# A change to a kernel

A Trainium2 kernel in raw Bass. Each change is traced through the code before it is run; then its result is given, and at the end why.

## The inputs

From the reference program:

~~~python
D_MODEL = 1024
BATCH = 1
SEQ = 1024
DEPTH = 1
GRID_W = 64
CTX_LEN = 256
MLSTM_HEADS = 4
MLSTM_DH = 128
MLSTM_W = MLSTM_HEADS * MLSTM_DH
MLSTM_CHUNK = 64
QK_CONV = 3
N_GATES = 4 * MLSTM_HEADS
ATTN_HEADS = 8
KV_HEADS = 2
ATTN_DH = 64
ATTN_W = ATTN_HEADS * ATTN_DH
KV_W = KV_HEADS * ATTN_DH
GQA_GROUP = ATTN_HEADS // KV_HEADS
WINDOW = 128
ATTN_BLOCK = 128
ROPE_BASE = 10000.0
ROPE_AXIS_PAIRS = ATTN_DH // 4
MIX_W = MLSTM_W + ATTN_W
IN_SPLITS = (2 * MLSTM_W, 3 * MLSTM_W, 4 * MLSTM_W, 4 * MLSTM_W + N_GATES,
             4 * MLSTM_W + N_GATES + ATTN_W, 4 * MLSTM_W + N_GATES + ATTN_W + KV_W)
IN_COLS = 4 * MLSTM_W + N_GATES + ATTN_W + 2 * KV_W
D_FF = 2816
FFN_CONV = 3
EPS = 1e-6
POOL_WINDOWS = (2, 4, 8, 16)
POOL_GROUP = D_MODEL // 8
POOL_WIDTH = len(POOL_WINDOWS) * POOL_GROUP
DIL_PAIRS = ((128, 1), (512, 4), (2048, 16))
DIL_HEADS_PER_GROUP = 4
DIL_HEADS = len(DIL_PAIRS) * DIL_HEADS_PER_GROUP
DIL_HEAD_DIM = 64
REL_BUCKETS = 32
def setup_inputs(seed=0):
    out = dict(first_inputs(seed))
    for name, value in second_inputs(seed + 1).items():
        if name != "x":
            out[name + "_2"] = value
    return out
def setup_inputs(seed=0):
    import zlib
    import numpy as np
    out = dict(_drawn_inputs(seed))
    spreads = {}
    factors = {'ctx': 2.746,
     'norm_mix': 8.0,
     'norm_ffn': 7.132,
     'qk_conv_b': 64.0,
     'mlstm_norm': 8.0,
     'attn_sink': 8.0,
     'ffn_conv_b': 8.0,
     'attn_norm_g_2': 4.157,
     'pool_scale_2': 6.547,
     's5_a_re_2': 64.0,
     's5_a_im_2': 28.352,
     's5_log_dt_2': 30.144,
     's5_b_re_2': 40.448,
     's5_b_im_2': 39.688,
     's5_c_re_2': 40.776,
     's5_c_im_2': 39.776,
     'ffn_norm_g_2': 13.094,
     'final_norm_g_2': 8.019,
     'rel_bias_2': 3.092}
    for name, (base, spread) in spreads.items():
        noise = np.random.default_rng([zlib.crc32(name.encode()), seed]).standard_normal(out[name].shape)
        drawn = base * np.exp(spread * noise) if base else spread * noise
        out[name] = jnp.asarray(drawn.astype(out[name].dtype))
    for name, factor in factors.items():
        out[name] = (out[name] * factor).astype(out[name].dtype)
    return out
~~~

## The kernel

This version passes the check below. Parts that the changes do not touch are left out, as marked.

~~~python
from contextlib import ExitStack
import numpy as np
import concourse.bass as bass
from concourse import mybir
F32 = mybir.dt.float32
F32R = mybir.dt.float32r
ALU = mybir.AluOpType
ACT = mybir.ActivationFunctionType
AX = mybir.AxisListType
P = 128
D = 1024
DK = D // P
T = 1024
TC = 256
TA = T + TC
NB = T // P
NBA = TA // P
# ... lines 18 to 22 left out
MH, AH, KVH, GRP = 4, 8, 2, 4
OFF_QK, OFF_V, OFF_O, OFF_G, OFF_QA, OFF_KA, OFF_VA = 0, 1024, 1536, 2048, 2064, 2576, 2704
NG = 16
MLSTM_TILES = list(range(MH, 2 * MH)) + list(range(MH))
# ... lines 27 to 31 left out
HALVES = [(0, BANK), (BANK, BANK)]
XCHUNKS = HALVES + [(T, TC)]
class Count:
    def __init__(self, sem):
        self.sem, self.base = sem, 0
class Chain:
    def __init__(self, sem):
        self.sem, self.eng, self.base, self.n = sem, None, 0, 0
    def on(self, eng):
        self.eng = eng
        return self
# ... lines 43 to 61 left out
        self.ps = ctx.enter_context(nc.psum_tensor("ps", [P, 8, BANK], F32))
# ... lines 63 to 70 left out
    def sem(self, name):
        sem = self.nc.alloc_semaphore(name=name)
        if not self.lasting:
            self.stage_sems.append(sem)
        return sem
# ... lines 76 to 79 left out
    def sb(self, name, shape, ctx=None, dtype=F32):
        self.names[name] = self.names.get(name, 0) + 1
        if self.names[name] > 1:
            name = f"{name}_{self.names[name]}"
        return (ctx or self.ctx).enter_context(self.nc.sbuf_tensor(name, shape, dtype))
# ... lines 85 to 189 left out
def build(nc, io):
    with ExitStack() as ctx:
        c = Core(nc, ctx)
        c.io = io
        c.eps = c.sb("eps", [P, 16])
        xT = c.sb("xT", [P, DK, T])
        c.x_at = nc.sbuf_base - 4 * DK * T
        ident, ones = c.sb("ident", [P, P]), c.sb("ones", [P, P])
        ada = c.sb("ada", [P, 48, 2])
        c.ones = ones
        c.vec = c.sb("vec", [P, 3, P])
# ... lines 201 to 204 left out
        x_saved = nc.dram_tensor("x_saved0", (P, DK, T), F32, kind="Internal").ap()
        mix_saved = nc.dram_tensor("mix_saved", (P, DK, T), F32, kind="Internal").ap()
        with ExitStack() as s1:
            at = nc.sbuf_base
            h_hi, h_lo = split_pair(c, "h", [P, DK, TA], s1)
            h = nc.alloc_sbuf_tensor_at("h_plain", [P, DK, TA], F32, offset=at + 4 * DK * TA)
            late = nc.alloc_sbuf_tensor_at("h_late", [P, 2, DK * TA], F32, offset=at)
            opening(c, io, xT, ident, ones, ada, gains, gainx, h, h_hi, h_lo, x_saved, s5)
            c.end_stage()
# ... lines 214 to 223 stand in the diff
            xn, h = pair_at(c, "xn", HID_AT), pair_at(c, "h", H_AT)
            kept = nc.dram_tensor("hid_kept", (P, FK // 2, 7, BANK), F32, kind="Internal").ap()
            down = []
            up1 = seven_products(c, io, "up1", io["w_up"][0], h, xT, ada[:, 24:32, 0], (Z_AT, c.x_at), kept,
                                 c.vec[:, 1, 32:32 + 4 * FK].rearrange("p (j f) -> p j f", j=4), down)
# ... lines 229 to 233 left out
            down1, ahead, xn_saved, finish = seven_down(
# ... lines 235 to 241 left out
def opening(c, io, xT, ident, ones, ada, gains, gainx, h, h_hi, h_lo, x_saved, s5):
# ... lines 243 to 246 left out
    with ExitStack() as tmp:
# ... lines 248 to 251 left out
        stage = io_rows[:, 2 * D:4 * D].rearrange("p (s k t) -> p s k t", s=2, k=DK)
# ... lines 253 to 261 left out
        acc = c.ps[:, 5, 0:96].rearrange("p (m j) -> p m j", j=2)
# ... lines 263 to 265 left out
        vec_loaded, vec_turned, vec_ready, sc_ready, cleared, picked, dt_ready = (
# ... lines 267 to 275 left out
        conv = [io["qk_conv_w"][0].rearrange("j n -> (j n)"), io["qk_conv_b"][0], io["ffn_conv_w"][0].rearrange("j n -> (j n)"), io["ffn_conv_b"][0]]
# ... lines 277 to 543 left out
class TileStream:
    def __init__(self, c, name, jobs, hi, lo, bank, bufs, per=3):
        self.per, self.products = per, 3 * DK // per
        self.c, self.jobs, self.hi, self.lo, self.bank = c, jobs, hi, lo, bank
# ... lines 548 to 550 left out
        self.hi_made, self.made, self.acc, self.turned, self.taken = (
            c.sem(f"{name}_{n}") for n in ("hi_made", "made", "acc", "turned", "taken"))
        self.emptied = [c.sem(f"{name}_emptied{s}") for s in range(2)]
        self.chunks, self.first, self.pieces = [], [], [0]
        for i, (loads, chunks, put, turn) in enumerate(jobs):
# ... lines 556 to 567 left out
        for q, (i, ci, at, size) in enumerate(self.chunks):
# ... lines 569 to 571 left out
        self.slots = per * (len(self.chunks) + 2)
    def slot_after(self, i):
        return self.per * self.first[i + 1] + 1
    def wait_job(self, eng, i):
        for par in range(2):
            n = sum(1 for q in range(self.first[i + 1]) if q % 2 == par)
            if n:
                eng.wait_ge(self.emptied[par], n)
    def tile_of(self, slot):
        q, j = divmod(slot, self.per)
        late = 2 * self.per // 3
# ... lines 583 to 589 stand in the diff
                cols = view.shape[2]
                sp.dma_start(self.raw[:, n % 3, :].rearrange("p (k n) -> p k n", k=4)[:, :, at:at + cols],
                             view[:, 4 * kh:4 * kh + 4, :]).then_inc(self.loaded[n % 3], 16)
        def next_load(n):
            if n + 3 < self.halves:
                sp.wait_ge(self.made, n + 1)
                load(n + 3)
        for n in range(min(3, self.halves)):
# ... lines 598 to 609 stand in the diff
            pool.wait_ge(self.loaded[n % 3], self.loads_to[n + 1][n % 3])
            if i >= 2:
                pool.wait_ge(self.acc, self.first[i - 1])
            part = slice(4 * kh * P, 4 * kh * P + 4 * P)
            nc.gpsimd.tensor_copy(self.w_hi[:, i % 2, part], self.raw[:, n % 3, :]).then_inc(self.hi_made, 1)
            pool.wait_ge(self.hi_made, n + 1)
            nc.gpsimd.tensor_tensor(self.w_lo[:, i % 2, part], self.raw[:, n % 3, :], self.w_hi[:, i % 2, part].bitcast(F32),
# ... lines 617 to 622 stand in the diff
                make(n)
            yield
    def pe(self, pe):
        nc, ps = self.c.nc, self.c.ps
        for slot in range(self.slots):
            q, j = divmod(slot, self.per)
            if q < len(self.chunks):
                i, ci, at, size = self.chunks[q]
# ... lines 631 to 644 left out
    def turn(self, pe, q):
        i, ci, at, size = self.chunks[q]
        bank, ident, stage, place = self.jobs[i][3]
# ... lines 648 to 653 left out
    def empty(self, eng, mine, slot):
        q, j = divmod(slot, self.per)
        if j == 0 and 0 < q <= len(self.chunks):
            i, ci, at, size = self.chunks[q - 1]
            if (ci == 0) == mine:
                eng.wait_ge(self.acc, q)
                self.jobs[i][2](eng, ci, at, size, self.c.ps[:, self.bank + (q - 1) % 2, 0:size]).then_inc(self.emptied[(q - 1) % 2], 1)
        if j == 0 and q - 2 in self.turn_no and (self.turn_no[q - 2] % 2 == 0) == mine:
            i, ci, at, size = self.chunks[q - 2]
            bank, ident, stage, place = self.jobs[i][3]
            eng.wait_ge(self.turned, self.turn_no[q - 2] + 1)
            place(eng, at // P, size // P, self.c.ps[:, bank, 0:size].rearrange("p (b e) -> p b e", e=P)).then_inc(self.taken, 1)
    def dve(self, dve):
        for slot in range(self.slots):
            self.empty(self.c.nc.vector, True, slot)
            yield
    def act(self, act):
        for slot in range(self.slots):
            self.empty(self.c.nc.scalar, False, slot)
            yield
def woven_by(order, *sides):
    for n in order:
        next(sides[n], None)
    for side in sides:
        for _ in side:
            pass
def mlstm_jobs(io):
    w_in = io["w_in"][0].rearrange("(k p) n -> p k n", p=P)
# ... lines 682 to 690 stand in the diff
        flat = scratch[:, :, :].rearrange("p k t -> p (k t)")
# ... lines 692 to 698 stand in the diff
        mask, sink = c.sb("band", [P, W], tmp), c.sb("sink", [P, AH], tmp)
        lg = c.sb("lg", [P, 2, 2, W + TC + 1], tmp)
        st = c.sb("st", [P, 4, 3, 2], tmp)
        pt = c.sb("pt", [P, 2, 2, 5, P], tmp)
        y = c.sb("y", [P, 2, P], tmp)
        A, C, TR = 2, 4, 6
# ... lines 705 to 713 stand in the diff
            def put(eng, ci, at, size, acc):
                if m:
                    eng.wait_ge(roped, m)
                if m == 1:
                    eng.wait_ge(st_.turned, 3)
                if m == 0 and ci == 2:
                    c.act.on(nc.scalar)(nc.scalar.mul(kT[0:64, 0, T:TA], acc[0:64], 0.125))
                    return nc.scalar.mul(kT[64:128, 1, T:TA], acc[64:128], 0.125)
                dst = stage[:, at:at + size]
                return eng.tensor_copy(dst, acc) if eng is nc.vector else eng.copy(dst, acc)
            return put
        def values_put(eng, ci, at, size, acc):
            eng.wait_ge(roped, 1)
            dst = stage[:, at:at + size]
            return eng.tensor_copy(dst, acc) if eng is nc.vector else eng.copy(dst, acc)
        def values_take(eng, b, n, acc):
# ... lines 730 to 747 stand in the diff
            if u in ROPE_AT:
                plan.append(("rope", 2 + ROPE_AT.index(u)))
        plan += [("o", N - 1), ("t", N)]
        order = [0] * st_.slot_after(0) + [1] + [0] * (st_.slot_after(2) - st_.slot_after(0)) + [1]
# ... lines 752 to 757 left out
        def side_pe(pe):
            def rotate(m):
                st_.wait_job(pe, ROPE_JOB[m])
                if m == 0:
                    pe.wait_ge(consts, 64)
                if m:
                    pe.wait_ge(roped, m)
                if units_before(m):
                    pe.wait_ge(band_read, units_before(m))
# ... lines 767 to 841 left out
        def side_dve(dve):
# ... lines 843 to 893 left out
        def side_act(act):
            step = c.act.on(act)
            def context(u):
# ... lines 897 to 899 left out
                if u >= 2:
                    act.wait_ge(t_ready, u - 1)
                nc.scalar.copy(lg[:, s, :, bw:bw + TC], c.ps[:, C:C + 2, 0:TC]).then_inc(ctx_read, 1)
            def exps(u):
                lo, hi, off = band(units[u][0])
                bw, s = hi - lo, u % 2
                act.wait_ge(max_ready, u + 1)
                if u >= 4:
                    act.wait_ge(y_scaled, u - 3)
# ... lines 909 to 911 left out
                last.then_inc(exp_ready, 1)
            def turned(u):
                nk = (band(units[u][0])[1] - band(units[u][0])[0]) // P + 2
                act.wait_ge(t_ready, u + 1)
                if u >= 2:
                    act.wait_ge(pv_ready, u - 1)
                to = pt[:, u % 2].rearrange("p h x q -> p (h x q)")
                if nk == 5:
                    nc.scalar.copy(to[:, 2 * BANK:2 * BANK + 2 * P], c.ps[:, C, TC:TC + 2 * P]).then_inc(t_c0, 1)
                else:
                    act.nop().then_inc(t_c0, 1)
                nc.scalar.copy(to[:, BANK:2 * BANK], c.ps[:, TR + 1, :]).then_inc(t_act, 1)
# ... lines 924 to 934 stand in the diff
                        context(u)
                    if u == 0:
                        exps(0)
                elif kind == "o":
                    if u + 2 < N:
                        exps(u + 2)
                elif kind == "t":
                    if u:
# ... lines 943 to 952 stand in the diff
                    sp.dma_start(swap[:, :], io["k_swap"]).then_inc(consts, 16)
                    sp.dma_start(rope[:, :, :], io["k_rope"]).then_inc(consts, 16)
                    sp.dma_start(mask[:, :], io["k_band"]).then_inc(consts, 16)
                    sp.dma_start(sink[:, :], bass.AP(io["attn_sink"].tensor, 0, [[0, P], [1, AH]])).then_inc(consts, 16)
                if kind == "rope" and u == 1:
                    sp.wait_ge(roped, 1)
                    st_.wait_job(sp, 0)
                    sp.dma_start(kT[64:128, 0, :], kT[0:64, 0, :]).then_inc(dup, 16)
                    sp.dma_start(kT[0:64, 1, :], kT[64:128, 1, :]).then_inc(dup, 16)
# ... lines 962 to 1008 stand in the diff
    floor = c.sb("floor", [P, 2, NB, MH], s2)
    decay = c.sb("decay", [P, MH, 2, NBA], s2)
# ... lines 1011 to 1029 stand in the diff
                    to = slice(0, TC)
                elif d:
                    to = slice(TA - at - size, TA - at)
                else:
                    to = slice(TC + at, TC + at + size)
                a, b = dst[rows_of(d), to], rev(acc[32 * x:32 * x + MH, :], d)
                last = eng.tensor_copy(a, b) if eng is nc.vector else eng.copy(a, b)
# ... lines 1037 to 1057 stand in the diff
            def place(eng, b, n, acc):
                dst = v[:, b:b + n, m, 0:P]
# ... lines 1060 to 1097 stand in the diff
        def gates_dve(dve):
            step = c.dve.on(dve)
            st.wait_job(dve, 0)
            dve.wait_ge(consts, 96)
            step(nc.vector.tensor_scalar(lf[:, :], lf[:, :], gb[:, 1:2], None, ALU.add))
            dve.nop().then_inc(soft_wanted, 1)
# ... lines 1104 to 1107 left out
            dve.wait_ge(soft_ready, 1)
# ... lines 1109 to 1159 left out
            dve.nop().then_inc(u_ready, 1)
# ... lines 1161 to 1163 left out
            dve.wait_ge(decay_ready, 1)
            for d in range(2):
                step(nc.vector.tensor_copy(decay[:, :, d, :], c.ps[:, DEC + d, 0:MH * NBA].rearrange("p (h j) -> p h j", h=MH)))
            dve.wait_ge(cols_ready, 1)
# ... lines 1168 to 1170 left out
        def gates_act(act):
            step = c.act.on(act)
            act.wait_ge(soft_wanted, 1)
            step(nc.scalar.activation(C[:, :], lf[:, :], ACT.Abs))
# ... lines 1175 to 1181 stand in the diff
            step(nc.scalar.activation(fall[:, :], fall[:, :], ACT.Exp))
            act.nop().then_inc(e_ready, 1)
            for _ in range(7):
                yield
            act.wait_ge(cols_ready, 1)
# ... lines 1187 to 1192 left out
        def gates_pe(pe):
            for _ in range(29):
                yield
            pe.wait_ge(e_ready, 1)
            pe.wait_ge(consts, 96)
            for h in range(MH):
                for d in range(2):
                    last = nc.tensor.matmul(c.ps[:, DEC + d, h * NBA:(h + 1) * NBA], sel[rows_of(d), h, :],
                                            fall[rows_of(d), :], start=True, stop=True)
            last.then_inc(decay_ready, 1)
            pe.wait_ge(u_ready, 1)
            for b in range(NBA):
                for w, src in enumerate((lf, C)):
                    last = nc.tensor.transpose(c.ps[:, KEY + w, b * R:(b + 1) * R], src[:, b * P:(b + 1) * P], ident[0:R, 0:R])
                if b < NB:
                    last = nc.tensor.transpose(c.ps[:, LOW, b * R:(b + 1) * R], lows[:, b * P:(b + 1) * P], ident[64:64 + R, 64:64 + R])
            last.then_inc(cols_ready, 1)
# ... lines 1210 to 1217 stand in the diff
            pool.nop().then_inc(cleared, 1)
# ... lines 1219 to 1225 stand in the diff
                        for w in range(2):
# ... lines 1227 to 1232 stand in the diff
            def _(pool):
                pool_first(pool)
                for _ in ahead[1]:
# ... lines 1236 to 1248 stand in the diff
    return [c.sb(f"{name}_{n}", shape, ctx, F32R) for n in ("hi", "lo")]
class Programs:
# ... lines 1251 to 1254 left out
    def __init__(self, load, split, bank, early, vector=None):
        self.load, self.split, self.bank, self.early, self.vector = load, split, bank, early, vector
# ... lines 1257 to 1278 left out
def product_norm(c, name, w, k_tiles, src, x, gate, first, bufs, h, gain, shift=None, outer=None, save=None, other=None, ahead=None, in_place=False, kept=None, lead=None, follow=None):
# ... lines 1280 to 1283 left out
    late = [DK - 1] if outer is None else [DK - 2, DK - 1]
# ... lines 1285 to 1294 left out
        c.sem(f"{name}_{n}") for n in ("first", "hi", "lo", "used", "summed", "taken", "squared", "added", "mean", "mean_read",
                                       "r", "scaled", "rounded"))
# ... lines 1297 to 1301 left out
    order = lambda half: [(k + DK // 2 * (half if in_place else 0)) % DK for k in range(DK)]
    split = lambda half: order(half)[0:DK // 2] if in_place and half else order(half)
# ... lines 1304 to 1357 left out
        step = c.act.on(act)
# ... lines 1359 to 1409 left out
        step = c.dve.on(dve)
# ... lines 1411 to 1488 left out
        for _ in work:
# ... lines 1490 to 1492 left out
        for n, _ in enumerate(tiles(1)):
# ... lines 1494 to 1498 left out
        step = c.pool.on(pool)
# ... lines 1500 to 1569 left out
    put = lambda n, shape, kind, where: nc.alloc_sbuf_tensor_at(f"{name}_{n}", shape, kind, offset=where)
# ... lines 1571 to 1575 left out
    put = lambda n, kind, where: c.nc.alloc_sbuf_tensor_at(f"{name}_{n}", [P, DK, T], kind, offset=where)
# ... lines 1577 to 1583 left out
    put = lambda n, shape, kind, where: nc.alloc_sbuf_tensor_at(f"{name}_{n}", shape, kind, offset=where)
# ... lines 1585 to 1616 left out
        at = sorted((weight(u), RAW + u % S))
# ... lines 1618 to 1655 left out
        step = c.act.on(act)
# ... lines 1657 to 1711 left out
        step = c.dve.on(dve)
# ... lines 1713 to 1828 left out
        for _ in work:
# ... lines 1830 to 1841 left out
        for _ in tiles(1):
            pass
    def gpsimd(pool):
        step = c.pool.on(pool)
# ... lines 1846 to 1913 left out
    put = lambda n, shape, kind, where: nc.alloc_sbuf_tensor_at(f"{name}_{n}", shape, kind, offset=where)
# ... lines 1915 to 1927 left out
    tap = put("tap", [P, 2, T], F32, free_at + 16 * T)
# ... lines 1929 to 1933 left out
    order = [(0, 0), (0, 1), (1, 0), (1, 1)] + [(t, i) for t in range(FK) for i in range(2 if t < 2 else 0, N)]
    place = {step: e for e, step in enumerate(order)}
    stored, sums_stored = ([c.sem(f"{name}_{n}{s}") for s in range(2)] for n in ("stored", "sums_stored"))
# ... lines 1937 to 1952 left out
        e, _ = entry(t, i)
# ... lines 1954 to 1956 left out
        at = tile_of(t) * P + part * FF
# ... lines 1958 to 1983 left out
        _, s = entry(t, i)
# ... lines 1985 to 1995 left out
        dst = source(t, i)
        slot_free(dve, t, i)
        if which in (1, 2):
# ... lines 1999 to 2003 left out
        for which in range(4):
# ... lines 2005 to 2205 left out
    at, views = 0, []
# ... lines 2207 to 2211 left out
def mlstm_chunks(c, late, qkT, v, negC, carry, keyw, floor, decay, sel, mgain, ident, saved):
# ... lines 2213 to 2224 left out
    with ExitStack() as tmp:
        ktok, hsum, mask, sq = carve(late[:, 0], [NBA * 512, NB * 512, 2 * P, 512])
        mixT = carve(late[:, 1], [DK * T])[0].rearrange("p (k t) -> p k t", k=DK)
# ... lines 2228 to 2234 left out
        st = c.sb("ml_st", [P, 2, 2, MH, E1], tmp)
# ... lines 2236 to 2247 left out
        O, C = wide(4), wide(6)
# ... lines 2249 to 2500 left out
    out2, _, _ = product_norm(c, "out2", io["w_out_2"][0], DK, xT, x2, None, (x2, saved[1]),
                              product_buffers(c, "out2", (HID_AT, HID_AT + 8 * D, H_AT + 8 * DK * T)), h, lambda k: gains[:, 4, k:k + 1],
                              save=(x2, saved[2]), in_place=True, lead=lead, follow=up2)
    down2, _, _, _ = seven_down(c, "down2", io["w_down_2"][0], xT, None, (xT, saved[2]), None,
                             lambda k: gains[:, 5, k:k + 1], None, None, None, kept, up2.lead)
    down.append(down2)
    in_one_block(c.nc, (merged, out2, up2, down2, turn_out(c, io, xT, ident, down2)))
def turn_out(c, io, xT, ident, down):
    nc = c.nc
    SLOTS, EARLY = 4, NB // 2
    rows = nc.alloc_sbuf_tensor_at("out_rows", [P, SLOTS, D], F32, offset=H_AT)
    turned, dve_copied, act_copied = c.sem("out_turned"), c.sem("out_dve"), c.sem("out_act")
    stored = [c.sem(f"out_stored{s}") for s in range(SLOTS)]
# ... lines 2514 to 2551 left out
    def __init__(self, c, name, jobs, hi, lo, turn_bank, ctx, at=None):
        self.c, self.jobs, self.hi, self.lo, self.turn_bank = c, jobs, hi, lo, turn_bank
# ... lines 2554 to 2560 left out
        self.stage = c.sb("stage", [P, T], ctx) if turn_bank is not None and ctx is not None else None
# ... lines 2562 to 2565 left out
        self.acc = [c.sem(f"{name}_acc{h}") for h in range(2)]
# ... lines 2567 to 2571 left out
        self.slots = 3 * (self.units + 2)
    def wait_job(self, eng, i):
        for h in range(2):
            eng.wait_ge(self.emptied[h], i + 1)
        if self.turn_no[i] is not None:
            eng.wait_ge(self.taken, 2 * self.turn_no[i] + 2)
    def sp(self, sp):
        def load(n):
            i, kh = divmod(n, 2)
            sp.dma_start(self.raw[:, n % 3, :].rearrange("p (k n) -> p k n", k=4),
                         self.jobs[i][0][:, 4 * kh:4 * kh + 4, :]).then_inc(self.loaded[n % 3], 16)
        for n in range(3):
            load(n)
        for n in range(self.units + 2):
            if n + 3 < self.units:
                sp.wait_ge(self.made, n + 1)
                load(n + 3)
            for j in range(3):
                yield
    def pool(self, pool):
        nc = self.c.nc
        def halves(n):
            pool.wait_ge(self.loaded[n % 3], 16 * (n // 3 + 1))
            if n >= 2:
                pool.wait_ge(self.used if n % 2 == 0 else self.acc[1], n // 2)
            nc.gpsimd.tensor_copy(self.w_hi[:, n % 2, :], self.raw[:, n % 3, :]).then_inc(self.hi_made, 1)
            pool.wait_ge(self.hi_made, n + 1)
            nc.gpsimd.tensor_tensor(self.w_lo[:, n % 2, :], self.raw[:, n % 3, :], self.w_hi[:, n % 2, :].bitcast(F32),
                                    ALU.subtract).then_inc(self.made, 1)
        halves(0)
        for n in range(self.units + 2):
            if n + 1 < self.units:
                halves(n + 1)
            for j in range(3):
                yield
    def pe(self, pe):
        nc, ps = self.c.nc, self.c.ps
# ... lines 2609 to 2648 left out
        view, put, turns, place = self.jobs[i]
        eng.wait_ge(self.acc[half], i + 1)
        acc = self.c.ps[:, half, :]
# ... lines 2652 to 2664 left out
    def dve(self, dve):
        for n in range(self.units + 2):
            yield
            yield
            if n % 2:
                self.empty(self.c.nc.vector, (n - 1) // 2, 0)
            else:
                self.take(self.c.nc.vector, n // 2 - 1, 0)
            yield
    def act(self, act):
        for n in range(self.units + 2):
            if n % 2 == 0:
                self.empty(self.c.nc.scalar, n // 2 - 1, 1)
            yield
            if n % 2:
                self.take(self.c.nc.scalar, (n - 3) // 2, 1)
            yield
            yield
# ... lines 2683 to 2686 left out
        for _ in rest:
            pass
def spread(n_stream, n_side):
    order, taken = [], 0
# ... lines 2691 to 2699 left out
    jobs = [job(O_POOL + g * P, None) for g in range(len(POOLS))]
    for g in DIL_ORDER:
        at = O_DIL + g * 256
        jobs += [job(col, None) for col in (at, at + P, at + 768, at + 768 + P)] + [job(at + 1536 + m * P, True) for m in range(2)]
    return jobs + [job(O_SB + 1024 + h * P, True) for h in range(4)] + [job(O_SB + h * P, None) for h in (0, 1, 4, 5)]
def pool_and_dilated(c, io, st, ahead, yT, spare, ident, s2):
    nc = c.nc
    G = len(POOLS)
    ROW = DH * DE + DH
    ORDER = DIL_ORDER
    scratch = nc.dram_tensor("dil_scratch", (2, T, ROW), F32, kind="Internal").ap()
# ... lines 2711 to 2729 left out
    S0, TR, OB = 3, 5, 7
# ... lines 2731 to 2738 left out
    def to_tile(dst, scale=None):
        def put(eng, half, acc):
            dst_half = dst[:, half * BANK:(half + 1) * BANK]
            if eng is nc.vector:
                return eng.tensor_copy(dst_half, acc) if scale is None else eng.tensor_scalar(dst_half, acc, scale, None, ALU.mult)
            return eng.copy(dst_half, acc) if scale is None else eng.mul(dst_half, acc, scale)
# ... lines 2745 to 2750 left out
    def after(sem, count, fn):
        def wrapped(eng, *rest):
            eng.wait_ge(sem, count)
            return fn(eng, *rest)
        return wrapped
# ... lines 2756 to 2768 left out
    jobs = [(to_tile(u[:, g, :]), None, None) for g in range(G)]
# ... lines 2770 to 2785 left out
    st.stage = c.sb("stage", [P, T], s2)
# ... lines 2787 to 2789 left out
    sub_ready, e_ready, y_ready, y_turned, y_copied = (c.sem("dily_" + n) for n in ("sub", "exp", "y", "turned", "copied"))
# ... lines 2791 to 2793 left out
    order = spread(2 * 3 * G + lead, N_SET) + spread(36, N_POOL) + spread(36, N_DIL) + spread(36, N_DIL)
# ... lines 2795 to 2835 left out
                    pe.wait_ge(sem["t_dve"], b)
                    pe.wait_ge(sem["t_act"], b)
# ... lines 2838 to 2843 left out
                pe.wait_ge(sem["t_dve"], b + 1)
                pe.wait_ge(sem["t_act"], b + 1)
# ... lines 2846 to 2881 left out
        step = c.dve.on(dve)
# ... lines 2883 to 2932 left out
                dve.nop().then_inc(sem["t_dve"], 1)
# ... lines 2934 to 2989 left out
        step = c.act.on(act)
# ... lines 2991 to 3020 left out
                act.nop().then_inc(sem["t_act"], 1)
# ... lines 3022 to 3055 left out
        for sem in ahead[2]:
# ... lines 3057 to 3116 left out
        def put(eng, half, acc):
            dst_half = dst[:, half * BANK:(half + 1) * BANK]
            if eng is nc.vector:
                return eng.tensor_copy(dst_half, acc) if scale is None else eng.tensor_scalar(dst_half, acc, scale, None, ALU.mult)
            return eng.copy(dst_half, acc) if scale is None else eng.mul(dst_half, acc, scale)
        return put
    def to_chunks(m):
        def put(eng, half, acc):
            if m:
                eng.wait_ge(u_stored, 16 * (2 * m))
            dst, by_step = u_perm[:, half], acc.rearrange("p (k s) -> p s k", s=S5_L)
            return eng.tensor_copy(dst, by_step) if eng is nc.vector else eng.copy(dst, by_step)
# ... lines 3129 to 3293 left out
        def side_sp(sp):
            yield
            for u in range(N + 3):
                yield
        def stream_sp(sp):
            inner, n_slot = st.sp(sp), 0
            first = 2 * 4
            for _ in inner:
                n, j = divmod(n_slot, 3)
                if n >= first + 2 and n % 2 == 0 and j == 1:
                    m = (n - first - 2) // 2
                    for half in range(2):
                        sp.wait_ge(st.emptied[half], 4 + m + 1)
                        sp.dma_start(u_dram[8 * m:8 * m + 8, :, :, half * (S5_N // 2):(half + 1) * (S5_N // 2)].rearrange("g ch s k -> (g ch) s k"),
                                     u_perm[:, half]).then_inc(u_stored, 16)
                n_slot += 1
                yield
            sp.wait_ge(u_stored, 16 * 8)
# ... lines 3312 to 3410 left out
    def pool(self, pool):
        nc, step = self.c.nc, self.c.pool.on(pool)
        tt = lambda out, a, b, op: step(nc.gpsimd.tensor_tensor(out, a, b, op))
        shape = [P, QT, S5_L, SC]
        back = lambda p: p[:, :, S5_L - 1::-1].unsqueeze(3).to_broadcast(shape)
        over = lambda j: self.bb[:, j].unsqueeze(2).to_broadcast(shape)
        bpre, tmpb, pre, pim = self.bpre, self.tmpb, self.pre, self.pim
        pool.wait_ge(self.bbar_ready, 1)
        tt(bpre[:, 0], over(0), back(pre), ALU.mult)
        tt(tmpb, over(1), back(pim), ALU.mult)
        tt(bpre[:, 0], bpre[:, 0], tmpb, ALU.subtract)
        pool.nop().then_inc(self.b_ready, 1)
        tt(bpre[:, 1], over(0), back(pim), ALU.mult)
        tt(tmpb, over(1), back(pre), ALU.mult)
        tt(bpre[:, 1], bpre[:, 1], tmpb, ALU.add)
        pool.nop().then_inc(self.b_ready, 1)
# ... lines 3427 to 3588 left out
def merge(c, io, s5, xn_hi, xn_lo, yT, spare, s2):
    nc = c.nc
    M, POW = DK // 2, S5_L + 1
# ... lines 3592 to 3976 left out
~~~

## The check

Each version is built for the chip and then run in the instruction-level simulator with its race detector on. The run must end, and the outputs must be finite and agree with the reference within bounds. A version can fail by a data race, a semaphore race, a deadlock, NaN or inf, wrong values, a read of memory that it has not written, or a refusal by the build. The simulator fills memory that was never written with NaN and refuses most reads of bytes that still belong to an earlier tile.

## Change 1, to the kernel above

~~~diff
--- before.py
+++ after.py
@@ -214,10 +214,11 @@
             bufs = [nc.alloc_sbuf_tensor_at("stream_" + n, [P, size], kind, offset=STREAM_AT + at)
                     for n, size, kind, at in (("raw", 12 * P, F32, 0), ("hi", 2 * D, F32R, 48 * P), ("lo", 2 * D, F32R, 48 * P + 8 * D))]
             gates = TileStream(c, "ms", mlstm_jobs(io), h_hi, h_lo, 0, bufs)
-            ahead = attention(c, io, h_hi, h_lo, xT, ident, mix_saved, bufs, gates)
+            qk_saved = nc.dram_tensor("qk_saved", (P, 2 * MH, TA), F32, kind="Internal").ap()
+            ahead = attention(c, io, h_hi, h_lo, xT, ident, mix_saved, qk_saved, bufs, gates)
             assert at == HID_AT
             with ExitStack() as s2:
-                mixT = mlstm(c, io, gates, ahead, late, xT, ident, mix_saved, ada, x_saved, s2)
+                mixT = mlstm(c, io, gates, ahead, late, xT, ident, mix_saved, qk_saved, ada, x_saved, s2)
             c.end_stage()
             saved = [nc.dram_tensor(f"x_saved{n}", (P, DK, T), F32, kind="Internal").ap() for n in range(1, 4)]
             hid = nc.alloc_sbuf_tensor_at("hid", [P, FK, T], F32, offset=HID_AT)
@@ -583,7 +584,7 @@
         if q < len(self.chunks) and self.chunks[q][1] == 0 and j in (0, late):
             return 2 * (self.chunks[q][0] + 1) + j // late
         return None
-    def sp(self, sp):
+    def sp(self, sp, begun_ahead=False):
         def load(n):
             i, kh = divmod(n, 2)
             for at, view in self.jobs[i][0]:
@@ -598,12 +599,14 @@
             load(n)
         next_load(0)
         next_load(1)
+        if begun_ahead:
+            yield
         for slot in range(self.slots):
             n = self.tile_of(slot)
             if n is not None and n < self.halves:
                 next_load(n)
             yield
-    def pool(self, pool):
+    def pool(self, pool, begun_ahead=False):
         nc = self.c.nc
         def make(n):
             i, kh = divmod(n, 2)
@@ -617,6 +620,8 @@
                                     ALU.subtract).then_inc(self.made, 1)
         make(0)
         make(1)
+        if begun_ahead:
+            yield
         for slot in range(self.slots):
             n = self.tile_of(slot)
             if n is not None and n < self.halves:
@@ -682,9 +687,8 @@
     cols = lambda at: [(0, w_in[:, :, at:at + P])]
     gate_cols = [(32 * x, w_in[:, :, OFF_G + MH * x:OFF_G + MH * x + MH]) for x in range(4)]
     jobs = [[gate_cols, XCHUNKS, None, None]]
-    jobs += [[cols(OFF_QK + t * P), XCHUNKS, None, None] for t in MLSTM_TILES]
     return jobs + [[cols(OFF_V + m * P), XCHUNKS, None, True] for m in range(MH)]
-def attention(c, io, h_hi, h_lo, scratch, ident, mix_saved, bufs, gates):
+def attention(c, io, h_hi, h_lo, scratch, ident, mix_saved, qk_saved, bufs, gates):
     nc = c.nc
     w_in = io["w_in"][0].rearrange("(k p) n -> p k n", p=P)
     with ExitStack() as tmp:
@@ -692,7 +696,9 @@
         qT = flat[:, 0:4 * T].rearrange("p (g t) -> p g t", g=4)
         kT = flat[:, 4 * T:4 * T + 2 * TA].rearrange("p (g t) -> p g t", g=KVH)
         va = flat[:, 4 * T + 2 * TA:4 * T + 3 * TA].rearrange("p (b e) -> p b e", e=P)
-        mixT = c.sb("mixT", [P, DK, T], tmp)
+        PADW = TA + 3
+        ys, og = c.sb("ys", [P, 2, T], tmp), c.sb("og", [P, 2, T], tmp)
+        pads, tap = c.sb("pads", [P, 2, PADW], tmp), c.sb("tap", [P, PADW - 2], tmp)
         W = 3 * P
         stage = c.sb("stage", [P, TA], tmp)
         rope, swap = c.sb("rope", [P, 2, T], tmp), c.sb("swap", [P, P], tmp)
@@ -705,9 +711,10 @@
         units = [(n, g) for g in range(AH // 2) for n in range(NB)]
         N = len(units)
         consts, dup, swapped, roped = (c.sem("at_" + n) for n in ("consts", "dup", "swapped", "roped"))
-        sc_ready, band_read, ctx_read, max_ready, exp_ready, t_ready, t_dve, t_c0, t_act, pv_ready, y_scaled, y_turned, y_out, gated, mix_stored = (
+        sc_ready, band_read, ctx_read, max_ready, exp_ready, t_ready, t_dve, t_c0, t_act, pv_ready, y_scaled, y_turned, y_out, gated, y_stored, gate_stored = (
             c.sem("at_" + n) for n in ("scores", "band_read", "ctx_read", "max", "exp", "t", "t_dve", "t_c0", "t_act", "pv", "y_scaled",
-                                       "y_turned", "y_out", "gated", "stored"))
+                                       "y_turned", "y_out", "gated", "y_stored", "gate_stored"))
+        pads_cleared, conv_done, tap_saved = (c.sem("at_" + n) for n in ("pads_cleared", "conv", "tap_saved"))
         def cols(at):
             return [(0, w_in[:, :, at:at + P])]
         def to_stage(m):
@@ -730,18 +737,38 @@
             return eng.tensor_copy(va[:, b:b + n, :], acc) if eng is nc.vector else eng.copy(va[:, b:b + n, :], acc)
         def gate_put(m):
             def put(eng, ci, at, size, acc):
-                dst = mixT[:, m, at:at + size]
+                if m >= 2:
+                    eng.wait_ge(gate_stored, 32)
+                dst = og[:, m % 2, at:at + size]
                 return eng.tensor_copy(dst, acc) if eng is nc.vector else eng.copy(dst, acc)
             return put
-        jobs = [(cols(OFF_KA), XCHUNKS, to_stage(0), None), (cols(OFF_VA), XCHUNKS, values_put, (TR, ident, stage, values_take))]
-        jobs += [(cols(OFF_QA + m * P), HALVES, to_stage(m + 1), None) for m in range(4)]
-        jobs += [(cols(OFF_O + m * P), HALVES, gate_put(m), None) for m in range(4)]
+        def pad_put(x):
+            def put(eng, ci, at, size, acc):
+                eng.wait_ge(pads_cleared, 3)
+                if x >= 2:
+                    eng.wait_ge(conv_done, x - 1)
+                dst = pads[:, x % 2, 1 + at + (ci == 2):1 + at + (ci == 2) + size]
+                return eng.tensor_copy(dst, acc) if eng is nc.vector else eng.copy(dst, acc)
+            return put
+        kinds = {"k": (OFF_KA, XCHUNKS, to_stage(0), None), "v": (OFF_VA, XCHUNKS, values_put, (TR, ident, stage, values_take))}
+        for m in range(4):
+            kinds[f"q{m}"] = (OFF_QA + m * P, HALVES, to_stage(m + 1), None)
+            kinds[f"o{m}"] = (OFF_O + m * P, HALVES, gate_put(m), None)
+        for x, t in enumerate(MLSTM_TILES):
+            kinds[f"m{x}"] = (OFF_QK + t * P, XCHUNKS, pad_put(x), None)
+        names = "k v q0 m0 q1 m1 m2 q2 m3 m4 q3 o0 o1 m5 m6 o2 o3 m7".split()
+        jobs = [(cols(kinds[n][0]),) + kinds[n][1:] for n in names]
+        job_of = {n: i for i, n in enumerate(names)}
         st_ = TileStream(c, "at", jobs, h_hi, h_lo, 0, bufs, per=6)
         raw_cleared = c.sem("at_raw_cleared")
         feed, make = [], []
-        ROPE_JOB = [0, 2, 3, 4, 5]
-        ROPE_AT = (5, 9, 13)
-        GATED = {23: 0}
+        ROPE_JOB = [job_of[n] for n in ("k", "q0", "q1", "q2", "q3")]
+        ROPE_AT = (6, 12, 20)
+        after = lambda n, chunks, slot: st_.per * (st_.first[job_of[n] + 1] + chunks) + slot
+        conv_at = {after(f"m{x}", 0, 2 * j + 2): (x, j) for x in range(2 * MH) for j in range(3)}
+        saved_at = {after(f"m{x}", 1, 3): x for x in range(2 * MH)}
+        gate_at = {after(f"o{2 * x + 1}", 0, 3): x for x in range(2)}
+        stored_at = {after(f"o{2 * x + 1}", 0, 5): x for x in range(2)}
         plan = [("rope", 0), ("rope", 1), ("s", 0)]
         for u in range(N):
             plan += [("s", u + 1), ("o", u - 1), ("t", u)]
@@ -924,11 +951,9 @@
             def output(u):
                 n, g = units[u]
                 act.wait_ge(y_turned, u + 1)
-                nc.scalar.copy(mixT[:, 4 + g, n * P:(n + 1) * P], c.ps[:, C + 1, TC + P:TC + 2 * P]).then_inc(y_out, 1)
-            def gate(x):
-                for m in (2 * x, 2 * x + 1):
-                    st_.wait_job(act, 6 + m)
-                nc.scalar.activation(mixT[:, 2 * x:2 * x + 2, :], mixT[:, 2 * x:2 * x + 2, :], ACT.Sigmoid).then_inc(gated, 1)
+                if g >= 2:
+                    act.wait_ge(y_stored, 16 * (g - 1))
+                nc.scalar.copy(ys[:, g % 2, n * P:(n + 1) * P], c.ps[:, C + 1, TC + P:TC + 2 * P]).then_inc(y_out, 1)
             for kind, u in plan:
                 if kind == "s":
                     if u < N:
@@ -943,10 +968,7 @@
                         output(u - 1)
                     if u < N:
                         turned(u)
-                    if u in GATED:
-                        gate(GATED[u])
                 yield
-            gate(1)
         def side_sp(sp):
             for kind, u in plan:
                 if kind == "rope" and u == 0:
@@ -962,47 +984,89 @@
                 if kind == "t" and u and u % NB == 0:
                     g = u // NB - 1
                     sp.wait_ge(y_out, NB * (g + 1))
-                    sp.dma_start(mix_saved[:, 4 + g, :], mixT[:, 4 + g, :]).then_inc(mix_stored, 16)
+                    sp.dma_start(mix_saved[:, 4 + g, :], ys[:, g % 2, :]).then_inc(y_stored, 16)
                 yield
-            for x in range(2):
-                sp.wait_ge(gated, x + 1)
-                for m in (2 * x, 2 * x + 1):
-                    sp.dma_start(mix_saved[:, m, :], mixT[:, m, :]).then_inc(mix_stored, 16)
+        def stream_dve(dve):
+            step = c.dve.on(dve)
+            for slot, _ in enumerate(st_.dve(dve)):
+                if slot in conv_at:
+                    x, j = conv_at[slot]
+                    t, pad = MLSTM_TILES[x], pads[:, x % 2, :]
+                    w = [c.vec[:, 1, DK * i + t:DK * i + t + 1] for i in range(4)]
+                    if j == 0:
+                        st_.wait_job(dve, job_of[f"m{x}"])
+                        if x:
+                            dve.wait_ge(tap_saved, 32 * x)
+                        step(nc.vector.tensor_scalar(tap[:, :], pad[:, 1:PADW - 1], w[1], w[3], ALU.mult, ALU.add))
+                    elif j == 1:
+                        step(nc.vector.scalar_tensor_tensor(tap[:, :], pad[:, 0:PADW - 2], w[0], tap[:, :], ALU.mult, ALU.add))
+                    else:
+                        nc.vector.scalar_tensor_tensor(tap[:, :], pad[:, 2:PADW], w[2], tap[:, :], ALU.mult, ALU.add).then_inc(conv_done, 1)
+                yield
+        def stream_act(act):
+            for slot, _ in enumerate(st_.act(act)):
+                if slot in gate_at:
+                    for m in (2 * gate_at[slot], 2 * gate_at[slot] + 1):
+                        st_.wait_job(act, job_of[f"o{m}"])
+                    nc.scalar.activation(og[:, :, :], og[:, :, :], ACT.Sigmoid).then_inc(gated, 1)
+                yield
+        def stream_sp(sp):
+            def save(x):
+                sp.wait_ge(conv_done, x + 1)
+                t = MLSTM_TILES[x]
+                sp.dma_start(qk_saved[:, t, 0:T], tap[:, 0:T]).then_inc(tap_saved, 16)
+                sp.dma_start(qk_saved[:, t, T:TA], tap[:, T + 1:TA + 1]).then_inc(tap_saved, 16)
+            for slot, _ in enumerate(st_.sp(sp)):
+                if slot in saved_at:
+                    save(saved_at[slot])
+                if slot in stored_at:
+                    x = stored_at[slot]
+                    sp.wait_ge(gated, x + 1)
+                    for m in (2 * x, 2 * x + 1):
+                        sp.dma_start(mix_saved[:, m, :], og[:, m % 2, :]).then_inc(gate_stored, 16)
+                yield
+            for slot, x in saved_at.items():
+                if slot >= st_.slots:
+                    save(x)
         first = [0, 1] + order[1:order.index(1)] + order[order.index(1) + 1:]
         with nc.Block() as block:
             @block.sync
             def _(sp):
-                woven_by(first, st_.sp(sp), side_sp(sp))
+                woven_by(first, stream_sp(sp), side_sp(sp))
                 sp.wait_ge(raw_cleared, 1)
-                feed.append(gates.sp(sp))
+                feed.append(gates.sp(sp, begun_ahead=True))
                 next(feed[0])
-                sp.wait_ge(mix_stored, 16 * 8)
+                next(feed[0])
             @block.gpsimd
             def _(pool):
+                for edge in (0, T + 1, PADW - 1):
+                    nc.gpsimd.memset(pads[:, :, edge:edge + 1], 0.0).then_inc(pads_cleared, 1)
                 for _ in st_.pool(pool):
                     pass
                 pool.wait_ge(st_.made, st_.halves)
                 nc.gpsimd.memset(st_.raw[:, :, :], 0.0).then_inc(raw_cleared, 1)
-                st_.wait_job(pool, len(jobs) - 1)
-                make.append(gates.pool(pool))
+                assert len(jobs) % 2 == 0
+                pool.wait_ge(st_.acc, st_.first[len(jobs) - 1])
+                make.append(gates.pool(pool, begun_ahead=True))
+                next(make[0])
+                pool.wait_ge(st_.acc, st_.first[len(jobs)])
                 next(make[0])
             @block.tensor
             def _(pe):
                 woven_by(order, st_.pe(pe), side_pe(pe))
             @block.vector
             def _(dve):
-                woven_by(order, st_.dve(dve), side_dve(dve))
+                woven_by(order, stream_dve(dve), side_dve(dve))
             @block.scalar
             def _(act):
-                woven_by(order, st_.act(act), side_act(act))
-    return feed[0], make[0]
-def mlstm(c, io, st, ahead, late, xT, ident, mix_saved, ada, x_saved, s2):
+                woven_by(order, stream_act(act), side_act(act))
+    return feed[0], make[0], ((tap_saved, 32 * 2 * MH), (y_stored, 16 * 4), (gate_stored, 16 * 4))
+def mlstm(c, io, st, ahead, late, xT, ident, mix_saved, qk_saved, ada, x_saved, s2):
     nc = c.nc
     R = 32 + MH
     flat = xT[:, :, :].rearrange("p k t -> p (k t)")
     v = flat[:, 0:NBA * MH * (P + 1)].rearrange("p (b h e) -> p b h e", b=NBA, h=MH)
     at = NBA * MH * (P + 1)
-    tap = flat[:, at:at + TA + 1]
     carry, lows = (flat[p:p + R, at + TA + 1:at + TA + 1 + T] for p in (0, 64))
     qkT = c.sb("qkT", [P, 2 * MH, TA], s2)
     keyw = c.sb("keyw", [P, 2, 2, NBA, MH], s2)
@@ -1011,19 +1075,18 @@
     sel = c.sb("sel", [R, MH, P], s2)
     negC = c.sb("negC", [R, T], s2)
     with ExitStack() as tmp:
-        PADW = TA + 3
-        pad = c.sb("pad", [P, PADW], tmp)
+        stage = c.sb("v_stage", [P, TA], tmp)
         li, lf, C = (c.sb("gate_" + n, [R, TA], tmp) for n in ("i", "f", "c"))
         gb = c.sb("gb", [R, 2], tmp)
         zero = c.sb("zero", [R, P], tmp)
         small = c.sb("small", [R, 4, NBA], tmp)
         fall = c.sb("fall", [R, NBA], tmp)
-        consts, cleared, conv_ready, silu_done, soft_ready, soft_wanted, m_ready, e_ready, u_ready, cols_ready, decay_ready, keys_taken = (
-            c.sem("ms_" + n) for n in ("consts", "cleared", "conv", "silu", "soft", "soft_wanted", "m", "e", "u", "cols", "decay", "keys"))
+        consts, cleared, qk_loaded, soft_ready, soft_wanted, m_ready, e_ready, u_ready, cols_ready, decay_ready, keys_taken = (
+            c.sem("ms_" + n) for n in ("consts", "cleared", "qk_loaded", "soft", "soft_wanted", "m", "e", "u", "cols", "decay", "keys"))
         rev = lambda ap, d: ap[:, ::-1] if d else ap
         rows_of = lambda d: slice(32 * d, 32 * d + MH)
         def gate_put(eng, ci, at, size, acc):
-            eng.wait_ge(cleared, 2)
+            eng.wait_ge(cleared, 1)
             chain = c.dve.on(eng) if eng is nc.vector else c.act.on(eng)
             for x, (d, dst) in enumerate(((0, li), (0, lf), (1, li), (1, lf))):
                 if ci == 2:
@@ -1037,21 +1100,11 @@
                 if x < 3:
                     chain(last)
             return last
-        def pad_put(t):
-            def put(eng, ci, at, size, acc):
-                eng.wait_ge(cleared, 2)
-                if t:
-                    eng.wait_ge(conv_ready, t)
-                dst = pad[:, 1 + at + (ci == 2):1 + at + (ci == 2) + size]
-                return eng.tensor_copy(dst, acc) if eng is nc.vector else eng.copy(dst, acc)
-            return put
         def v_put(m):
             def put(eng, ci, at, size, acc):
-                if m == 0:
-                    eng.wait_ge(conv_ready, 2 * MH)
-                else:
+                if m:
                     eng.wait_ge(st.turned, 3 * m)
-                dst = pad[:, at:at + size]
+                dst = stage[:, at:at + size]
                 return eng.tensor_copy(dst, acc) if eng is nc.vector else eng.copy(dst, acc)
             return put
         def v_take(m):
@@ -1060,38 +1113,16 @@
                 return eng.tensor_copy(dst, acc) if eng is nc.vector else eng.copy(dst, acc)
             return place
         TURN, KEY, LOW, DEC = 2, 3, 5, 6
-        tiles = MLSTM_TILES
+        SILU_AT = 8
         st.jobs[0][2] = gate_put
-        for x in range(2 * MH):
-            st.jobs[1 + x][2] = pad_put(x)
         for m in range(MH):
-            st.jobs[1 + 2 * MH + m][2:4] = v_put(m), (TURN, ident, pad, v_take(m))
-        W3 = PADW - 2
-        def order_with(conv_later):
-            order, conv_at = [], [st.slot_after(1 + x) + conv_later for x in range(2 * MH)]
-            for slot in range(st.slots):
-                order += [0] + [1] * (slot + 1 in conv_at) + [2] * (slot >= 10)
-            return order
-        def conv_dve(dve):
-            step = c.dve.on(dve)
-            for x, t in enumerate(tiles):
-                w = [c.vec[:, 1, DK * j + t:DK * j + t + 1] for j in range(4)]
-                st.wait_job(dve, 1 + x)
-                if x:
-                    dve.wait_ge(silu_done, x)
-                step(nc.vector.tensor_scalar(tap[:, 0:W3], pad[:, 1:W3 + 1], w[1], w[3], ALU.mult, ALU.add))
-                step(nc.vector.scalar_tensor_tensor(tap[:, 0:W3], pad[:, 0:W3], w[0], tap[:, 0:W3], ALU.mult, ALU.add))
-                step(nc.vector.scalar_tensor_tensor(tap[:, 0:W3], pad[:, 2:W3 + 2], w[2], tap[:, 0:W3], ALU.mult, ALU.add))
-                dve.nop().then_inc(conv_ready, 1)
-                yield
-        def conv_act(act):
-            step = c.act.on(act)
-            for x, t in enumerate(tiles):
-                act.wait_ge(conv_ready, x + 1)
-                step(nc.scalar.activation(qkT[:, t, 0:T], tap[:, 0:T], ACT.Silu))
-                step(nc.scalar.activation(qkT[:, t, T:TA], tap[:, T + 1:TA + 1], ACT.Silu))
-                act.nop().then_inc(silu_done, 1)
-                yield
+            st.jobs[1 + m][2:4] = v_put(m), (TURN, ident, stage, v_take(m))
+        order = []
+        for slot in range(st.slots):
+            order += [0] + [1] * (slot >= 10)
+        def silu(t, act):
+            act.wait_ge(qk_loaded, 16 * (t + 1))
+            nc.scalar.activation(qkT[:, t, :], qkT[:, t, :], ACT.Silu)
         blk = lambda ap: ap.rearrange("p (b t) -> p b t", t=P)
         spans = [(slice(T, TA), slice(0, TC)), (slice(0, T), slice(TC, TA))]
         natural = ((slice(T, TA), slice(0, TC)), (slice(0, T), slice(TC, TA)))
@@ -1175,7 +1206,9 @@
             step(nc.scalar.activation(C[:, :], C[:, :], ACT.Exp, scale=-1.0))
             step(nc.scalar.activation(C[:, :], C[:, :], ACT.Ln, bias=1.0))
             act.nop().then_inc(soft_ready, 1)
-            for _ in range(24):
+            for slot in range(24):
+                if SILU_AT <= slot < SILU_AT + 2 * MH:
+                    silu(slot - SILU_AT, act)
                 yield
             act.wait_ge(m_ready, 1)
             step(nc.scalar.activation(carry, carry, ACT.Exp))
@@ -1210,8 +1243,6 @@
             yield
         def pool_first(pool):
             step = c.pool.on(pool)
-            step(nc.gpsimd.memset(pad[:, :], 0.0))
-            pool.nop().then_inc(cleared, 1)
             for t in (li[:, :], lf[:, :], negC[:, :], carry, lows, fall[:, :], gb[:, :]):
                 step(nc.gpsimd.memset(t, 0.0))
             step(nc.gpsimd.memset(zero[:, :], 0.0))
@@ -1219,7 +1250,7 @@
         with nc.Block() as block:
             @block.sync
             def _(sp):
-                sp.wait_ge(cleared, 2)
+                sp.wait_ge(cleared, 1)
                 gate_b = io["gate_b"][0]
                 for d in range(2):
                     with nc.allow_non_contiguous_dma("gate bias, one element to a partition"):
@@ -1227,6 +1258,10 @@
                             at = (2 * d + w) * MH
                             sp.dma_start(gb[rows_of(d), w:w + 1], gate_b[at:at + MH].rearrange("(h o) -> h o", o=1)).then_inc(consts, 16)
                     sp.dma_start(sel[rows_of(d), :, :], io["k_sel"]).then_inc(consts, 16)
+                for sem, count in ahead[2]:
+                    sp.wait_ge(sem, count)
+                for t in range(2 * MH):
+                    sp.dma_start(qkT[:, t, :], qk_saved[:, t, :]).then_inc(qk_loaded, 16)
                 for _ in ahead[0]:
                     pass
             @block.gpsimd
@@ -1236,13 +1271,13 @@
                     pass
             @block.tensor
             def _(pe):
-                woven_by([n for n in order_with(0) if n != 1], st.pe(pe), iter(()), gates_pe(pe))
+                woven_by(order, st.pe(pe), gates_pe(pe))
             @block.vector
             def _(dve):
-                woven_by(order_with(0), st.dve(dve), conv_dve(dve), gates_dve(dve))
+                woven_by(order, st.dve(dve), gates_dve(dve))
             @block.scalar
             def _(act):
-                woven_by(order_with(2), st.act(act), conv_act(act), gates_act(act))
+                woven_by(order, st.act(act), gates_act(act))
     mixT = mlstm_chunks(c, late, qkT, v, negC, carry, keyw, floor, decay, sel, c.vec[:, 0, 116:120], ident, mix_saved)
     return mixT
 def split_pair(c, name, shape, ctx):
~~~

### Trace

1. The diff, in order.
 - Driver: adds DRAM `qk_saved` [P, 8, 1280], passed to both stages.
 - `TileStream.sp`/`pool`: optional extra `yield` after the opening loads or makes.
 - `mlstm_jobs`: drops eight q/k jobs, leaving gates and four v jobs.
 - `attention` buffers: `mixT` becomes `ys`, `og`, `pads`, `tap`. Semaphores `y_stored`, `gate_stored`, `pads_cleared`, `conv_done`, `tap_saved` are added.
 - Attention jobs: `pad_put`, 18 named jobs, new slot maps.
 - `output` uses two `ys` rows. Gating, convolution and saves move to `stream_act`, `stream_dve`, `stream_sp`.
 - Blocks: edge memsets, two-step gate feed, no final store wait; `ahead[2]` carries three waits.
 - `mlstm`: the convolution goes; v staging moves to `v_stage`; `qkT` is loaded by eight DMAs on `qk_loaded`, and `silu(t)` works in place.

2. Do the pad columns cover every convolution read? PADW is 1283. Chunks at 0 and 512 write columns 1..1024. Chunk 2 writes `1 + 1024 + 1` = 1026 up to 1281. The memsets write 0, 1025 and 1282. Taps read 0..1280, 1..1281 and 2..1282. Each put waits for `pads_cleared` 3, the total of three memsets. Every byte has a writer.

3. Can a pad or tap be overwritten early? For x = 0 and 1 the two pad slots are distinct. For x = 2, `conv_done >= 1` frees slot 0; for x = 7, `conv_done >= 6` covers x = 5. At x = 1 the vector engine waits for `tap_saved` 32, both saves of x = 0. The saves of x = 1 need `conv_done` 2, which comes after that wait. Thus 32 can only be the two earlier DMAs. At x = 7 the value is 224 by the same argument. Tap reuse closes.

4. Do the slot waits circulate? If F is the first chunk after job m_x, its last chunk is emptied in slot 6F, before the first convolution at 6F+2. The last convolution part is at 6F+6, and the save at 6F+9. For m7 the stream has 6F+12 slots, so all are reached. The empty in slot 6F+6 precedes the last convolution part in that slot, but where it fills a pad, its put needs of the convolutions only the one two tiles earlier. No circular wait appears in the printed part.

5. Does gate storage reuse `og` safely? `o2` and `o3` wait for `gate_stored` 32. The first two stores follow `gated` 1. The next two need `gated` 2, which needs the o2 and o3 puts, themselves behind that wait. The value 32 is therefore unambiguous. The Sigmoid covers both rows after `wait_job` for both jobs.

6. The change removes the `mix_stored` wait for the DMAs that read `ys`, `og` or `tap` before the stage ends. Does a new tile write there? Per partition these take 8192 + 8192 + 10264 + 5124 = 31772 bytes. `qkT` is the first s2 allocation, 8·1280·4 = 40960 bytes, beginning at the same base if the asserted layout holds. Pool memsets write `li`, `lf`, `negC`, `carry` and others, none in `qkT`. The load queue first waits for `tap_saved` 256, `y_stored` 64 and `gate_stored` 64, full totals. Those overwrites and the DRAM read-after-write are ordered.

7. Does `y_stored` keep that separation for its intermediate waits? The wait is `act.wait_ge(y_stored, 16 * (g - 1))`. At g = 2 the value is 16. SP issues the g = 0 store after `y_out` 8 and the g = 1 store after `y_out` 16. Unit 15's output raises `y_out` to 16 before the scalar engine reaches unit 16's wait. SP then issues the g = 1 store without a wait on `y_stored` for the g = 0 store. Both stores add to one semaphore. At g = 3 the value 32 stands in the same way to the g = 2 store. No wait on `y_stored` itself excludes a mix of their counts; SP's waits on `made` between the stores may.

8. Does `qk_loaded` have the same form? SP runs `for t in range(2 * MH)` and issues `.then_inc(qk_loaded, 16)` eight times, with no wait between. The scalar engine, at slots 8..15, runs `act.wait_ge(qk_loaded, 16 * (t + 1))`. For t = 0 the value is 16 while up to 128 is on its way; for t = 3 it is 64; only t = 7 asks for the total of 128. The Trainium skill (DMA: Bandwidth & Descriptors) says that a DMA's 16 increments come from engines that finish independently, and that with two DMAs in flight on one semaphore the wait can pass before the earlier has landed. Shared issue from SP does not order completion. Thus 16 can be reached by some engines' shares of row 0 plus shares of row 1.

9. The consequence is concrete: `silu(0)` may read and rewrite `qkT[:, 0, :]` while part of that row is still arriving. Do other DMA semaphores in the printed code behave this way? `loaded[n % 3]` is split by buffer, `consts` is awaited at full totals, and `u_stored` is awaited at 32m before the next pair can be issued. None of those supplies an ordering for `qk_loaded`.

10. Do the remaining moves hold? `cleared` now has one increment and waits of 1. `v_stage` replaces the old pad for v: m = 0 needs no previous turn, and m > 0 waits for `turned` 3m. With 18 jobs the gate stream's first weight slot has parity 0; it waits for `first[17]` chunks, and the second make waits for `first[18]`. Two `next` calls on the feed match the added yield. These close. `mlstm_chunks` is unchanged and its hidden waits cannot be judged.

11. Shapes, padding, slot reuse and the hand-over between stages hold. One intermediate DMA wait does not: `qk_loaded`, with eight loads open at once and certain in structure on every schedule. The forecast is that the race detector reports a semaphore wait that different DMAs' increments can satisfy. A data race on the same bytes is the consequence and ranks second.

Verdict before the run: it fails with a semaphore race (chance of passing: 13 in 100).

### Result

The version failed with a semaphore race.

~~~text
SemaphoreRace: Activation (I-6428) waits for semaphore $163 ms_qk_loaded >= 16, which can be met by SP (I-5686) (incremented it to 16) and also by SP (I-5693) (incremented it to 128): on hardware the wait may pass after either.
~~~

## Trying a fix

Step 8 finds it: I-6428 is `silu(0)`'s wait on `ms_qk_loaded` ($163) for 16; I-5686 and I-5693 are the first and eighth loads, reaching 16 and 128. Waiting for 128 needs no extra semaphore. Step 7's `y_stored` gets an SP wait before each later store.

~~~diff
--- before.py
+++ after.py
@@ -985,4 +985,6 @@
                     g = u // NB - 1
                     sp.wait_ge(y_out, NB * (g + 1))
+                    if g:
+                        sp.wait_ge(y_stored, 16 * g)
                     sp.dma_start(mix_saved[:, 4 + g, :], ys[:, g % 2, :]).then_inc(y_stored, 16)
                 yield
@@ -1122,5 +1124,5 @@
             order += [0] + [1] * (slot >= 10)
         def silu(t, act):
-            act.wait_ge(qk_loaded, 16 * (t + 1))
+            act.wait_ge(qk_loaded, 16 * 2 * MH)
             nc.scalar.activation(qkT[:, t, :], qkT[:, t, :], ACT.Silu)
         blk = lambda ap: ap.rearrange("p (b t) -> p b t", t=P)
~~~

128 is the total of all eight loads, so no other increment can meet that wait, and none of the loads depends on a Silu. Each `y_stored` store now follows the full count of the earlier ones, so the values 16 and 32 are unambiguous. SP waits only for stores already issued, which adds no cycle. No memory or semaphore is added. The remaining risk is a second fault in the hidden lines, perhaps around the in-place Silu and its readers in `mlstm_chunks`. Chance of passing: 82 in 100.

The patched version passed the check.

The run confirms that the two edits together pass; neither was tested alone, so the `y_stored` edit is not proven necessary, and the patched version was not run on a chip. The patch cures the `qk_loaded` fault with more order than needed: `silu(0)` now waits for all eight rows, giving up the overlap of early Silus with later loads. SP also holds each later `ys` store until the earlier ones have landed.

## Why change 1 failed

The rule comes from the Trainium skill (DMA: Bandwidth & Descriptors): a DMA's increments come from engines that finish independently, so DMAs in flight on one semaphore can fill each other's count. A chip would be harmed: the in-place `nc.scalar.activation(qkT[:, t, :], qkT[:, t, :], ACT.Silu)` could run on a row that has not fully landed. Before the change, Silu read `tap` behind `conv_ready`, with no such loads.

The trace in hindsight. The forecast of a semaphore race was right, and step 8 decided it. Step 10 is wrong in "the second make waits for `first[18]`": `make(0)` and `make(1)` both run in the first `next(make[0])`, after the wait for `first[17]`. The wait for `first[18]` comes before the second `next`, which runs `make(2)`, the first make of the gate stream's next job. The ordering that step 10 concludes still holds. The failing run executed the `y_stored` waits of step 7 in the block before the one of `mlstm`, and the checker did not report them. Between the g = 0 and g = 1 stores SP waits for `made` counts that need weight loads queued behind the g = 0 store. The patched version orders these stores by an SP wait on `y_stored` as well. The pass settles for the simulator the pad, tap, `og` and hand-over doubts of steps 2 to 6 and 10; step 6 rested on an assumed common base.

To carry over. When a change adds several DMAs on one semaphore and consumers wait for intermediate multiples of 16, check for each such wait that every DMA whose increments it does not count is ordered after the wait, or after the increments that it does count; otherwise wait for the full total or give each in-flight buffer its own semaphore.
